# A change to a kernel

A Trainium2 kernel in raw Bass. Each change is traced through the code before it is run; then its result is given, and at the end why.

## The inputs

From the reference program:

~~~python
D_MODEL = 1024
BATCH = 1
SEQ = 1024
DEPTH = 1
DEC_BATCH = 8
DEC_SEQ = 8
PAST_LEN = 4096
PAGE_SIZE = 128
N_META = 16
N_HEADS = 8
QK_NOPE = 64
QK_ROPE = 32
QK_HEAD = QK_NOPE + QK_ROPE
V_HEAD = D_MODEL // N_HEADS
Q_LORA = 3 * D_MODEL // 8
KV_LORA = D_MODEL // 4
POOL_WIDTH = D_MODEL // 2
POOL_WINDOWS = (2, 4, 8, 16)
POOL_GROUPS = len(POOL_WINDOWS)
POOL_GROUP_WIDTH = POOL_WIDTH // POOL_GROUPS
POOL_GROUP_OUT = D_MODEL // POOL_GROUPS
POOL_STATE = max(POOL_WINDOWS) - 1
D_FF = 4 * D_MODEL
ROPE_BASE = 10000.0
EPS = 1e-6
Q_BLOCK = 128
SCALE = QK_HEAD ** -0.5
IN_WIDTHS = (POOL_WIDTH, Q_LORA, KV_LORA, QK_ROPE, 2 * D_MODEL)
D_IN = sum(IN_WIDTHS)
IN_SPLITS = tuple(int(s) for s in np.cumsum(IN_WIDTHS)[:-1])
kernel_name = "hybrid_pool_mla_decoder_step"
_drawn_inputs = setup_inputs
def setup_inputs(seed: int = 0) -> dict:
    key = jax.random.key(seed)
    ks = jax.random.split(key, 26)
    n_pages = PAST_LEN // PAGE_SIZE
    n_used = DEC_BATCH * n_pages
    n_phys = n_used + n_used // 4
    f32 = jnp.float32
    def nrm(k, shape, scale):
        return jax.random.normal(k, shape, f32) * scale
    def gain(k, n):
        return 1.0 + 0.1 * jax.random.normal(k, (n,), f32)
    page_table = jax.random.permutation(ks[5], n_phys)[:n_used].reshape(DEC_BATCH, n_pages).astype(jnp.int32)
    return {
        "x_prompt": nrm(ks[0], (BATCH, SEQ, D_MODEL), 1.0),
        "x_sample": nrm(ks[1], (DEC_BATCH, DEC_SEQ, D_MODEL), 1.0),
        "cache_kv_latent": nrm(ks[2], (n_phys, PAGE_SIZE, KV_LORA), 1.0),
        "cache_k_rope": nrm(ks[3], (n_phys, PAGE_SIZE, QK_ROPE), 1.0),
        "state_pool": nrm(ks[4], (DEC_BATCH, POOL_STATE, POOL_WIDTH), 1.0),
        "page_table": page_table,
        "meta_tokens": nrm(ks[6], (N_META, D_MODEL), 1.0),
        "g_attn": gain(ks[7], D_MODEL),
        "w_in": nrm(ks[8], (D_MODEL, D_IN), D_MODEL ** -0.5),
        "g_q_lat": gain(ks[9], Q_LORA),
        "w_uq": nrm(ks[10], (Q_LORA, N_HEADS * QK_HEAD), Q_LORA ** -0.5),
        "g_kv_lat": gain(ks[11], KV_LORA),
        "g_qn_nope": gain(ks[12], QK_NOPE),
        "g_qn_rope": gain(ks[13], QK_ROPE // 2),
        "w_uk": nrm(ks[14], (KV_LORA, N_HEADS, QK_NOPE), KV_LORA ** -0.5),
        "g_kn_nope": gain(ks[15], QK_NOPE),
        "g_kn_rope": gain(ks[16], QK_ROPE // 2),
        "w_uv": nrm(ks[17], (KV_LORA, N_HEADS, V_HEAD), KV_LORA ** -0.5),
        "w_pool_map": nrm(ks[18], (POOL_GROUPS, POOL_GROUP_WIDTH, POOL_GROUP_OUT), POOL_GROUP_WIDTH ** -0.5),
        "pool_scale": gain(ks[19], D_MODEL),
        "w_o": nrm(ks[20], (D_MODEL, D_MODEL), D_MODEL ** -0.5),
        "g_mlp": gain(ks[21], D_MODEL),
        "w_ff1": nrm(ks[22], (D_MODEL, D_FF), D_MODEL ** -0.5),
        "w_ff2": nrm(ks[23], (D_FF, D_MODEL), D_FF ** -0.5),
    }
def setup_inputs(seed=0):
    import zlib
    import numpy as np
    out = dict(_drawn_inputs(seed))
    spreads = {}
    factors = {'cache_kv_latent': 4.093,
     'cache_k_rope': 7.526,
     'g_q_lat': 8.0,
     'g_qn_nope': 8.0,
     'g_qn_rope': 8.0,
     'g_kn_nope': 8.0,
     'g_kn_rope': 8.0}
    for name, (base, spread) in spreads.items():
        noise = np.random.default_rng([zlib.crc32(name.encode()), seed]).standard_normal(out[name].shape)
        drawn = base * np.exp(spread * noise) if base else spread * noise
        out[name] = __import__('jax').numpy.asarray(drawn.astype(out[name].dtype))
    for name, factor in factors.items():
        out[name] = (out[name] * factor).astype(out[name].dtype)
    return out
~~~

## The kernel

This version passes the check below. Parts that the changes do not touch are left out, as marked.

~~~python
from contextlib import ExitStack
import numpy as np
import concourse.bass as bass
from concourse import mybir
from concourse.alu_op_type import AluOpType as ALU
ACT = mybir.ActivationFunctionType
F32 = mybir.dt.float32
F32R = mybir.dt.float32r
I32 = mybir.dt.int32
AX = mybir.AxisListType
RMAX = bass.bass_isa.ReduceOp.max
P = 128
D = 1024
KD = D // P
SEQ = 1024
# ... lines 16 to 19 left out
TS = NSEQ * NNEW
# ... lines 21 to 29 left out
FF = 4096
# ... lines 31 to 41 left out
EPS = 1e-6
NEG = -1e30
TOK = SEQ + TS
TOKM = TOK + META
FB = 256
# ... lines 47 to 57 left out
def allocator(nc, ctx):
    def sb(name, shape, dt=F32):
        return ctx.enter_context(nc.sbuf_tensor(name, list(shape), dt))
    def sem(name):
        return nc.alloc_semaphore(name)
    return sb, sem
def stage_allocator(nc, ctx):
    ctx.enter_context(nc.cleanup_on_exit())
    return allocator(nc, ctx)
def row(ap):
    return ap.rearrange("(a n) -> a n", a=1)
def col(ap):
    return ap.rearrange("(n a) -> n a", a=1)
def three_pass(nc, out, lh, ll, rh, rl, first, last):
    nc.tensor.matmul(out, lh, rh, start=first, stop=False)
    nc.tensor.matmul(out, lh, rl, start=False, stop=False)
    return nc.tensor.matmul(out, ll, rh, start=False, stop=last)
def f32(ap):
    return ap.bitcast(F32)
def load_constants(nc, A, C):
    with ExitStack() as ctx:
        sb, sem = stage_allocator(nc, ctx)
# ... lines 80 to 82 left out
        block = ctx.enter_context(nc.Block())
# ... lines 84 to 98 left out
        def _(pool):
            nc.gpsimd.memset(C["ident"][:], 0.0).then_inc(zeroed, 1)
            pool.wait_ge(zeroed, 1)
            nc.gpsimd.affine_select(out=C["ident"][:], in_=C["ident"][:], compare_op=ALU.not_equal, fill=1.0,
                                    base=0, pattern=[[-1, P]], channel_multiplier=1)
        @block.vector
        def _(dve):
            dve.wait_ge(const_in, 16 * 15)
            nc.vector.tensor_tensor(C["gqk"][:], gq[:, 0:1], gq[:, 1:2], ALU.mult)
            nc.vector.tensor_tensor(C["gqk_rope"][:], C["gr"][:, 0:1], C["gr"][:, 1:2], ALU.mult)
def front(nc, A, C, ps, tag, tiles, wlh, wll, w_uq, w_uk, cT, qT, kT, qk, ckr, WR):
    N = len(tiles)
    NP = min(2, N)
    with ExitStack() as ctx:
        sb, sem = stage_allocator(nc, ctx)
        n = lambda s: f"{tag}_{s}"
        x = sb(n("x"), [P, NP, D])
        xn = sb(n("xn"), [P, D])
        junk = sb(n("junk"), [P, D])
# ... lines 118 to 125 left out
        st = sb(n("st"), [P, N, 96])
        wraw = sb(n("wraw"), [P, WR, LAT])
        x_in = [sem(n(f"x_in{i}")) for i in range(2)]
        w_in = [sem(n(f"w_in{i}")) for i in range(WR)]
# ... lines 130 to 136 left out
        block = ctx.enter_context(nc.Block())
# ... lines 138 to 146 left out
        def _(sp):
            for i, (src, r, *_rest) in enumerate(tiles):
                wait_past(sp, s["xnd"], i - 1)
                sp.dma_start(x[0:r, i % 2, :], src).then_inc(x_in[i % 2], 16)
                if i == 0:
                    for k in range(KD):
                        wait_past(sp, wl_done, k - WR + 1)
                        sp.dma_start(wraw[:, k % WR, :], w_lat[:, k, :]).then_inc(w_in[k % WR], 16)
                    sp.dma_start(w_uq[:], A["w_uq"].rearrange("(k p) n -> p k n", p=P)).then_inc(uq_in, 16)
                    sp.dma_start(w_uk[:], A["w_uk"].rearrange("(k p) h d -> p k (h d)", p=P)).then_inc(uq_in, 16)
        @block.gpsimd
        def _(pool):
            for i, (_s, r, _t, _c, _q, c_out, kr_out) in enumerate(tiles):
                pool.wait_ge(s["ropek"], i + 1)
                pool.dma_start(c_out, ckr[0:r, i % 2, 0:KV]).then_inc(out_done[i % 2], 16)
                pool.dma_start(kr_out, ckr[0:r, i % 2, KV:KV + ROPE]).then_inc(out_done[i % 2], 16)
            for j in range(2):
                if N > j:
                    pool.wait_ge(out_done[j], 32 * ((N - j + 1) // 2))
# ... lines 166 to 421 left out
        sb, sem = stage_allocator(nc, ctx)
# ... lines 423 to 432 left out
        block = ctx.enter_context(nc.Block())
        qt_view = lambda s, rc: B["qt"][:, :, rc, s, :].rearrange("p b (h q) -> p b h q", h=H)
        @block.gpsimd
        def _(pool):
            nc.gpsimd.memset(mask[:], 0.0).then_inc(zeroed, 1)
            nc.gpsimd.memset(f32(B["qrz"][:]), 0.0).then_inc(zeroed, 1)
            pool.wait_ge(zeroed, 2)
            nc.gpsimd.affine_select(out=mask[:], in_=mask[:], compare_op=ALU.is_ge, fill=NEG, base=0,
                                    pattern=[[0, H], [1, NNEW]], channel_multiplier=-1).then_inc(masked, 1)
# ... lines 442 to 520 left out
def sample_attention(nc, A, C, ps, B):
    HQ = H * NNEW
    with ExitStack() as ctx:
        sb, sem = stage_allocator(nc, ctx)
# ... lines 525 to 533 left out
        ss = sb("ss", [P, 2, GP * H])
        var = sb("var", [P, 2, GP * H])
        sd = sb("sd", [P, 2, GP * H])
# ... lines 537 to 546 left out
        low = sb("low", [P, 2, GP * HQ])
        group_in = [sem(f"group_in{k}") for k in range(RING)]
        S = {k: sem("sa_" + k) for k in (
            "transposed", "hi", "lo", "kn", "sq", "ssq", "scored", "low", "summed", "krsq", "krss", "krv", "var", "sd", "rinv",
            "scaled", "newcopied", "lmax", "gmax", "shifted", "exp", "prob_hi",
            "prob_lo", "const", "c_hi", "c_lo", "ctx", "ctx_copied", "folded", "rden", "ctxn")}
        block = ctx.enter_context(nc.Block())
# ... lines 554 to 557 left out
            def load(k, lap, g):
                for j in range(GP):
                    page = nc.sync.value_load(C["pages"][0:1, bass.ds(g * GP + j, 1)], min_val=0, max_val=n_phys - 1)
                    sp.dma_start(c_ring[:, k, j, :], cache[bass.ds(page, 1), :, :].rearrange("a p n -> p (a n)")
                                 ).then_inc(group_in[k], 16)
                    sp.dma_start(kr_ring[:, k, j, :], krope[bass.ds(page, 1), :, :].rearrange("a p n -> p (a n)")
                                 ).then_inc(group_in[k], 16)
# ... lines 565 to 570 left out
        def steps(emit):
            def program(eng):
                if emit is pe_step:
                    eng.wait_ge(S["const"], 3)
                for g in range(RING):
                    emit(eng, g, g, 0, lambda x, g=g: 0 <= g - x, True)
                with eng.Fori(1, NG // RING) as lap:
                    for k in range(RING):
                        emit(eng, k, lap * RING + k, lap, lambda x: True, True)
                for g in range(NG, NG + LAG + 1):
                    emit(eng, g % RING, g, g // RING, lambda x, g=g: g - x < NG, False)
            return program
# ... lines 583 to 596 left out
                def high(j):
                    return nc.tensor.matmul(ps[:, 7, 0:KV + 2], prob_hl[:, gi * GP + j].rearrange("p s n -> p (s n)"),
                                            ch[:, kc % 2, j, :], start=gi == 0 and j == 0, stop=gi == GS - 1 and j == GP - 1)
                def low(j):
                    nc.tensor.matmul(ps[0:HQ, 7, 0:KV + 2], prob_hl[:, gi * GP + j, 0, :], cl[:, kc % 2, j, :],
                                     start=False, stop=False)
# ... lines 603 to 615 left out
                        nc.tensor.transpose(ps[:, rc, j * P:(j + 1) * P], c_ring[:, k, j, rc * P:(rc + 1) * P], C["ident"][:])
# ... lines 617 to 796 left out
        def _(dve):
            for j, (t, a, b, value) in enumerate(((ch, KV, KV + 1, 1.0), (ch, KV + 1, KV + 2, 0.0), (cl, KV, KV + 2, 0.0))):
                nc.vector.memset(f32(t[:, :, :, a:b]), value).then_inc(S["const"], 1)
            steps(dve_step)(dve)
# ... lines 801 to 803 left out
        sb, sem = stage_allocator(nc, ctx)
        ctxT = sb("ctxT", [P, 2, NSEQ, H, NNEW])
        uv_in, tp, tc, op = sem("sv_uv"), sem("sv_tp"), sem("sv_tc"), sem("sv_op")
        block = ctx.enter_context(nc.Block())
        @block.sync
        def _(sp):
            sp.dma_start(w_uv[:], A["w_uv"].rearrange("(k p) h d -> p k (h d)", p=P)).then_inc(uv_in, 16)
# ... lines 811 to 825 left out
        def _(dve):
            for rc in range(2):
                dve.wait_ge(tp, rc + 1)
                nc.vector.tensor_copy(ctxT[:, rc].rearrange("p b h q -> p (b h q)"), ps[:, rc, :]).then_inc(tc, 1)
            dve.wait_ge(op, 1)
            nc.vector.tensor_copy(oT8[:].rearrange("p h n -> p (h n)"), ps[:, 2, :])
# ... lines 832 to 856 left out
    side_in, side = {}, []
# ... lines 858 to 871 left out
        sb, sem = stage_allocator(nc, ctx)
# ... lines 873 to 886 left out
        w_in, row_in = sem("pa_w_in"), sem("pa_row_in")
        S = {k: sem("pa_" + k) for k in ("late0", "late", "const", "c_hi", "c_lo", "w_hi", "w_lo", "qk_hi", "k_lo", "q_lo",
                                         "side", "side_read", "v_hi", "top", "ntop", "row_hi", "row_lo",
                                         "scores", "exp", "p_hi", "p_lo", "pv", "rden", "out")}
        block = ctx.enter_context(nc.Block())
# ... lines 892 to 899 left out
        def _(pool):
            nc.gpsimd.memset(late[:], 0.0).then_inc(S["late0"], 1)
            pool.wait_ge(S["late0"], 1)
            nc.gpsimd.affine_select(out=late[:], in_=late[:], compare_op=ALU.is_ge, fill=NEG, base=0,
                                    pattern=[[1, P]], channel_multiplier=-1).then_inc(S["late"], 1)
            for h in range(H):
                src, hi, lo = sources(h)[0]
                pool.wait_ge(S["qk_hi"], 2 * h + 1)
                nc.gpsimd.tensor_tensor(lo[0:QK, h % 2, :], src, f32(hi[0:QK, h % 2, :]),
                                        ALU.subtract).then_inc(S["q_lo"], 1)
        @block.sync
        def _(sp):
            for rc in range(2):
                if rc:
                    sp.wait_ge(S["w_lo"], rc)
                sp.dma_start(w_raw, A["w_uv"].rearrange("(k p) h d -> p k (h d)", p=P)[:, rc, :]).then_inc(w_in, 16)
            for h in range(H):
                sp.wait_ge(S["row_lo"], h + 1)
                sp.dma_start(f32(qh[QK:QK + 1, h % 2, :]), f32(ntop_h[:])).then_inc(row_in, 16)
                sp.dma_start(f32(ql[QK:QK + 1, h % 2, :]), f32(ntop_l[:])).then_inc(row_in, 16)
# ... lines 920 to 957 left out
            nc.vector.tensor_copy(ident_r[:], C["ident"][:]).then_inc(S["const"], 1)
# ... lines 959 to 1059 left out
                        last = nc.tensor.transpose(ps[0:SEQ // P, n % 2, 0:P], ntop[:], C["ident"][:])
# ... lines 1061 to 1089 left out
def norm_transpose(nc, C, ps, tag, tiles, gain, load_gain, dst_h, dst_l, ahead):
    N = len(tiles)
    with ExitStack() as ctx:
        sb, sem = stage_allocator(nc, ctx)
        ring = sb(tag + "_x", [P, 4, D]) if tiles[0][1] is None else None
        xn = sb(tag + "_xn", [P, 2, D])
        junk = sb(tag + "_junk", [P, D])
        st = sb(tag + "_st", [P, N, 4])
        x_in = [sem(f"{tag}_in{i}") for i in range(4)]
        g_in, ahead_in = sem(tag + "_g"), sem(tag + "_ahead")
        S = {k: sem(f"{tag}_{k}") for k in ("ss", "var", "sd", "r", "xn", "tp", "hi", "lo")}
        block = ctx.enter_context(nc.Block())
# ... lines 1102 to 1106 left out
        src = lambda i: ring[:, i % 4, :] if ring is not None else tiles[i][1]
# ... lines 1108 to 1120 left out
        def _(act):
            for i in range(-1, N + 1):
                if i + 1 < N:
# ... lines 1124 to 1128 left out
                    nc.scalar.activation(junk[0:r, :], src(i + 1)[0:r, :], ACT.Square,
                                         accum_out=st[0:r, i + 1, 0:1]).then_inc(S["ss"], 1)
# ... lines 1131 to 1134 left out
                if i >= 1:
                    j = i - 1
                    r, c0 = tiles[j][2:]
# ... lines 1138 to 1143 left out
        def _(dve):
            if load_gain is not None:
                dve.wait_ge(g_in, 16)
            for i in range(-1, N + 1):
# ... lines 1148 to 1161 left out
                if i >= 1:
                    j = i - 1
                    r, c0 = tiles[j][2:]
# ... lines 1165 to 1187 left out
def merge_pieces(A, sb):
    M = {"raw": sb("m_raw", [P, 2, KD, P]), "wpm": sb("wpm", [P, 4, 256]), "pscale": sb("pscale", [P, 8]),
         "prev": sb("prev", [NSEQ * STATE, POOL])}
    w_all = A["w_in"].rearrange("(k p) n -> p k n", p=P)
    first = [(M["raw"][:, c], w_all[:, :, at:at + P]) for c, at in enumerate(merge_chunks()[:2])]
# ... lines 1193 to 1196 left out
def merge(nc, A, C, ps, xh, xl, oT, y, M):
    NB = 3
    groups_m = [(368 * i, 368 * (i + 1)) for i in range(3)]
    groups = [(0, 368), (368, 736), (736, TOK)]
    with ExitStack() as ctx:
        sb, sem = stage_allocator(nc, ctx)
        raw, wpm, pscale, prev = M["raw"], M["wpm"], M["pscale"], M["prev"]
        wh = sb("m_wh", [P, 2, KD, P], F32R)
        wl = sb("m_wl", [P, 2, KD, P], F32R)
# ... lines 1206 to 1211 left out
        tail = sb("tail", [P, 2, POOL])
        w_in = [sem(f"m_w{i}") for i in range(2)]
        S = {k: sem("m_" + k) for k in ("wh", "wl", "proj", "up", "uc", "prevp", "prevc", "pool_d", "chain", "sig",
                                        "poolp", "gp", "ga", "out", "tailp", "tailc", "tailo")}
        block = ctx.enter_context(nc.Block())
# ... lines 1217 to 1220 left out
        def _(sp):
            for c in range(2, NCH):
                sp.wait_ge(S["wl"], c - 1)
                sp.dma_start(raw[:, c % 2], w_all[:, :, cols[c]:cols[c] + P]).then_inc(w_in[c % 2], 16)
            sp.dma_start(y["state_s"][:, 0:STATE - NNEW, :], A["state_pool"][:, NNEW:STATE, :]).then_inc(S["tailo"], 16)
            sp.wait_ge(S["tailc"], 2)
            sp.dma_start(y["state_p"][0], tail[0:STATE, 0, :]).then_inc(S["tailo"], 16)
            for b in range(NSEQ):
                sp.dma_start(y["state_s"][b, STATE - NNEW:STATE, :], tail[NNEW * b:NNEW * (b + 1), 1, :]).then_inc(S["tailo"], 16)
            sp.wait_ge(S["tailo"], 16 * (2 + NSEQ))
# ... lines 1231 to 1264 left out
                        last = nc.tensor.transpose(ps[0:STATE, 6, g * P:(g + 1) * P], uP[:, g, TP - STATE:TP], C["ident"][:])
# ... lines 1266 to 1278 left out
        def _(act):
# ... lines 1280 to 1286 left out
            nc.scalar.activation(uS[:, :, :, 0:STATE],
                                 ps[:, 6, 0:480].rearrange("p (g b s) -> p g b s", g=4, b=NSEQ), ACT.Copy).then_inc(S["prevc"], 1)
            split(1)
            for c in range(NCH):
                b0 = NB * (c % 2)
                act.wait_ge(S["proj"], c + 1)
                if c < 4:
# ... lines 1294 to 1299 left out
                    nc.scalar.activation(uP[:, c, 0:META], ps[:, b0 + 2, TOK - 736:TOKM - 736], ACT.Copy).then_inc(S["uc"], 1)
# ... lines 1301 to 1312 left out
        def _(dve):
# ... lines 1314 to 1318 left out
            def split(c):
                dve.wait_ge(S["wh"], c + 1)
                nc.vector.tensor_tensor(wl[:, c % 2], raw[:, c % 2], f32(wh[:, c % 2]), ALU.subtract).then_inc(S["wl"], 1)
            def window(u, t, lo, out, g, shape):
                src, w, n = u, 1, shape
                cut = (lambda ap, a, b: ap[:, a:b]) if len(u.shape) == 2 else (lambda ap, a, b: ap[:, :, a:b])
                for s in range(g + 1):
                    dst = t[s % 2]
                    link(nc.vector.tensor_tensor(cut(dst, 2 * w - 1, n), cut(src, 2 * w - 1, n), cut(src, w - 1, n - w),
                                                 ALU.add))
                    src, w = dst, 2 * w
                nc.vector.scalar_tensor_tensor(out=out, in0=cut(src, lo, n), scalar=1.0 / w, in1=cut(u, lo, n),
                                               op0=ALU.mult, op1=ALU.subtract).then_inc(S["pool_d"], 1)
# ... lines 1332 to 1342 left out
            for k in range(2):
                dve.wait_ge(S["tailp"], k + 1)
                r = (STATE, TS)[k]
                nc.vector.tensor_copy(tail[0:r, k, :], ps[0:r, 6 + k, :]).then_inc(S["tailc"], 1)
            for j in range(KD):
                if 6 + 2 * j < NCH:
                    split(6 + 2 * j)
                for b, (lo, hi) in enumerate(groups):
                    i = 3 * j + b
                    dve.wait_ge(S["sig"], 2 * j + 1)
                    dve.wait_ge(S["poolp"], i + 1)
                    nc.vector.scalar_tensor_tensor(out=gate[:, 0, lo:hi], in0=ps[:, 6 + i % 2, 0:hi - lo],
                                                   scalar=pscale[:, j:j + 1], in1=gate[:, 0, lo:hi],
                                                   op0=ALU.mult, op1=ALU.mult).then_inc(S["gp"], 1)
                dve.wait_ge(S["sig"], 2 * j + 2)
                nc.vector.tensor_tensor(oT[:, j, :], oT[:, j, :], gate[:, 1, :], ALU.mult).then_inc(S["ga"], 1)
                dve.wait_ge(S["ga"], 2 * j + 1)
                dve.wait_ge(S["gp"], 3 * j + 3)
# ... lines 1361 to 1509 stand in the diff
                pe.wait_ge(S["w2l"], fb + 1)
                pe.wait_ge(S["zl"], 2 * t - 4)
                for i, (tile, half) in enumerate(pieces[n]):
# ... lines 1513 to 1518 stand in the diff
                            last = three_pass(nc, ps[:, bank, :], zh[:, par, a, tc:tc + P], zl[:, par, a, tc:tc + P],
                                              w2h[:, a, out], w2l[:, a, out], a == 0, a == 1)
                    else:
                        both = [zh[:, par, a, tc:tc + 2 * TS] for a in range(2)]
                        nc.tensor.matmul(ps[:, bank, :], both[0], w2h[:, 0, out], start=True, stop=False)
                        for a in range(2):
# ... lines 1525 to 1545 stand in the diff
                for a in range(2):
                    act.wait_ge(S["p1"], 2 * t + (a - 3))
# ... lines 1548 to 1571 stand in the diff
                        nc.vector.tensor_tensor(zh[:, par, a, w:w + TS], z[:, a, w - TS:w], f32(zh[:, par, a, w - TS:w]),
                                                ALU.subtract).then_inc(S["side"], 1)
                        w = w - TS
                        dve.wait_ge(S["side"], side_count(lap, k, a))
                    nc.vector.tensor_tensor(zl[:, par, a, 0:w], z[:, a, 0:w], f32(zh[:, par, a, 0:w]),
                                            ALU.subtract).then_inc(S["zl"], 1)
                    w = width[n]
            if valid(3):
                n = (k - 3) % NGR
                for i, (tile, half) in enumerate(pieces[n]):
                    bank = 4 + (6 * ((k - 3) % LAP) + i) % 4
# ... lines 1583 to 1596 stand in the diff
        ps = whole.enter_context(nc.psum_tensor("ps", [P, 8, 512], F32))
        C = {
            "ident": sb("ident", [P, P]), "rope": sb("rope", [P, INNER_ROPE_TILES * 64]),
            "g_attn": sb("g_attn_b", [P, D]), "g_ql": sb("g_ql_b", [P, QL]), "g_kv": sb("g_kv_b", [P, KV]),
            "gqk": sb("gqk", [QK, 1]), "gr": sb("gr", [ROPE, 2]), "gqk_rope": sb("gqk_rope", [ROPE, 1]),
            "pages": sb("pages", [1, NSEQ * NPAGE], I32),
        }
        load_constants(nc, A, C)
        oT8 = sb("oT8", [P, H, TS])
        xs = A["x_sample"].rearrange("b q n -> (b q) n")
        with ExitStack() as ctx:
            sb, _sem = allocator(nc, ctx)
# ... lines 1609 to 1614 left out
            with ExitStack() as inner:
                sbi, _sem = allocator(nc, inner)
# ... lines 1617 to 1620 left out
                with ExitStack() as weights:
                    sbw, _sem = allocator(nc, weights)
# ... lines 1623 to 1628 left out
            with nc.sbuf_tensor("s_w_uv", [P, 2, D], F32) as w_uv:
                sample_values(nc, A, C, ps, B, w_uv, oT8)
        with ExitStack() as rest:
            sb, _sem = allocator(nc, rest)
            oT = sb("oT", [P, H, TOK])
            xp = A["x_prompt"].rearrange("b (t p) n -> (b t) p n", p=P)
            with ExitStack() as ctx:
                sb, _sem = allocator(nc, ctx)
                cT = sb("p_cT", [P, 2, TP])
                qT, kT = oT, sb("p_kT", [QK, H, TP])
                with ExitStack() as inner:
                    sbi, _sem = allocator(nc, inner)
# ... lines 1641 to 1649 left out
            with nc.Block() as block:
                @block.vector
                def _(dve):
                    nc.vector.tensor_copy(oT[:, :, SEQ:TOK], oT8[:])
            with ExitStack() as ctx:
                sb, _sem = allocator(nc, ctx)
                xh, xl = sb("xh", [P, KD, TOKM], F32R), sb("xl", [P, KD, TOKM], F32R)
                tiles = [([(0, P, xp[t])], None, P, P * t) for t in range(8)]
                tiles.append(([(0, TS, xs), (TS, TS + META, A["meta_tokens"])], None, TS + META, SEQ))
# ... lines 1659 to 1678 stand in the diff
_OUTS = [("y_p", (1, SEQ, D)), ("y_s", (NSEQ, NNEW, D)), ("c_p", (1, TP, KV)), ("kr_p", (1, TP, ROPE)),
         ("state_p", (1, STATE, POOL)), ("c_s", (TS, KV)), ("kr_s", (TS, ROPE)), ("state_s", (NSEQ, STATE, POOL))]
def kernel(**inputs):
    import concourse.bacc as bacc
    from concourse.bass_utils import run_bass_kernel_spmd
    nc = bacc.Bacc("TRN2", target_bir_lowering=False, num_devices=1)
    arrays, A, y = {}, {}, {}
    for name in _INS:
        a = np.ascontiguousarray(inputs[name])
        arrays["in_" + name] = a
        A[name] = nc.dram_tensor("in_" + name, a.shape, mybir.dt.from_np(a.dtype), kind="ExternalInput").ap()
    table = rope_table()
    arrays["rope_table"] = table
    A["rope_table"] = nc.dram_tensor("rope_table", table.shape, F32, kind="ExternalInput").ap()
# ... lines 1693 to 1700 left out
~~~

## The check

Each version is built for the chip and then run in the instruction-level simulator with its race detector on. The run must end, and the outputs must be finite and agree with the reference within bounds. A version can fail by a data race, a semaphore race, a deadlock, NaN or inf, wrong values, a read of memory that it has not written, or a refusal by the build. The simulator fills memory that was never written with NaN and refuses most reads of bytes that still belong to an earlier tile.

## Change 1, to the kernel above

~~~diff
--- before.py
+++ after.py
@@ -1361,149 +1361,149 @@
                 nc.vector.tensor_tensor(oT[:, j, :], oT[:, j, :], gate[:, 0, :], ALU.add).then_inc(S["ga"], 1)
                 if 7 + 2 * j < NCH:
                     split(7 + 2 * j)
-def output_projection(nc, A, ps, m, h, x_into_h):
+def tail(nc, A, C, ps, m, x_tiles, results):
+    NF = FF // FB
+    NGR = 3
+    LAP = 2 * NGR
+    NS = NF * NGR
+    NT = 9
+    groups = [(0, (0, 1, 2)), (384, (3, 4, 5)), (768, (6, 7, 8))]
+    width = [384, 384, TOK - 768]
+    pieces = [[(t, hf) for t in g for hf in range(2)] for _c, g in groups]
     tiles = [(t, P) for t in range(8)] + [(8, TS)]
     with ExitStack() as ctx:
         sb, sem = stage_allocator(nc, ctx)
         mh = sb("mh", [P, KD, TOK], F32R)
         ml = sb("ml", [P, KD, TOK], F32R)
-        raw = sb("o_raw", [P, 4, 512])
-        wh = sb("o_wh", [P, 2, KD, 512], F32R)
-        wl = sb("o_wl", [P, 2, KD, 512], F32R)
-        w_in = [sem(f"o_w{i}") for i in range(4)]
-        x_in = sem("o_x")
-        S = {k: sem("o_" + k) for k in ("mh", "ml", "wh", "wl", "p", "h")}
+        w1h = sb("f_w1h", [P, 2, KD, FB], F32R)
+        w1l = sb("f_w1l", [P, 2, KD, FB], F32R)
+        late_h = sb("f_late_h", [P, KD * 512], F32R)
+        late_l = sb("f_late_l", [P, KD * 512], F32R)
+        raw1 = sb("f_raw1", [P, KD, FB])
+        raw2 = sb("f_raw2", [P, 2, D])
+        h8 = sb("h8", [P, D])
+        xn0 = sb("f_xn", [P, D])
+        st = sb("f_st", [P, NT, 4])
+        o_raw = raw1[:].rearrange("p k f -> p (k f)").rearrange("p (a n) -> p a n", a=4)
+        woh = [w1h[:].rearrange("p a k f -> p (a k f)").rearrange("p (k n) -> p k n", k=KD),
+               late_h[:].rearrange("p (k n) -> p k n", k=KD)]
+        wol = [w1l[:].rearrange("p a k f -> p (a k f)").rearrange("p (k n) -> p k n", k=KD),
+               late_l[:].rearrange("p (k n) -> p k n", k=KD)]
+        w2h = late_h[:, 0:2 * D].rearrange("p (a n) -> p a n", a=2)
+        w2l = late_l[:, 0:2 * D].rearrange("p (a n) -> p a n", a=2)
+        zh = late_h[:, 2 * D:2 * D + 4 * 384].rearrange("p (b a n) -> p b a n", b=2, a=2)
+        zl = late_l[:, 2 * D:2 * D + 4 * 384].rearrange("p (b a n) -> p b a n", b=2, a=2)
+        z = sb("f_z", [P, 2, 384])
+        junk = raw2[:, 0, :]
+        xn = [xn0[:], raw2[:, 1, :]]
+        halves = raw1[0:TS].rearrange("p k f -> p (k f)")[:, 0:D]
+        h07 = m[:].rearrange("p h n -> p (h n)")[:, 0:8 * D].rearrange("p (t n) -> p t n", n=D)
+        h = [h07[:, t, :] for t in range(8)] + [h8[:]]
+        gain = C["g_attn"]
+        in_o = [sem(f"o_w{i}") for i in range(4)]
+        x_in = [sem(f"o_x{t}") for t in range(NT)]
+        g_in = sem("o_gain")
+        in1, in2, stored = sem("f_in1"), sem("f_in2"), sem("f_stored")
+        folded_in, folded = sem("f_folded_in"), sem("f_folded")
+        S = {k: sem("f_" + k) for k in ("mh", "ml", "woh", "wol", "p", "h", "h8z", "ss", "var", "sd", "r", "xn", "tp", "hi",
+                                        "lo", "w1h", "w1l", "w2h", "w2l", "p1", "relu", "z", "zh", "side", "zl", "p2", "y")}
         block = ctx.enter_context(nc.Block())
         w_o = A["w_o"].rearrange("(k p) n -> p k n", p=P)
+        w1 = A["w_ff1"].rearrange("(k p) f -> p k f", p=P)
+        w2 = A["w_ff2"].rearrange("(c p) n -> p c n", p=P)
         @block.sync
         def _(sp):
-            for half in range(2):
-                for k in range(KD):
-                    i = KD * half + k
-                    if i >= 4:
-                        sp.wait_ge(S["wl"], i - 3)
-                    sp.dma_start(raw[:, i % 4, :], w_o[:, k, 512 * half:512 * half + 512]).then_inc(w_in[i % 4], 16)
+            for i in range(2 * KD):
+                half, k = i // KD, i % KD
+                if i >= 4:
+                    sp.wait_ge(S["wol"], i - 3)
+                sp.dma_start(o_raw[:, i % 4, :], w_o[:, k, 512 * half:512 * half + 512]).then_inc(in_o[i % 4], 16)
+                if i == 4:
+                    sp.dma_start(gain[:], row(A["g_mlp"]).broadcast_to([P, D])).then_inc(g_in, 16)
+            sp.wait_ge(S["wol"], 2 * KD)
+            sp.dma_start(raw1[:], w1[:, :, 0:FB]).then_inc(in1, 16)
+            sp.wait_ge(S["ss"], NT)
+            sp.wait_ge(S["tp"], 2 * (NT - 1))
+            sp.dma_start(raw2[:], w2[:, 0:2, :]).then_inc(in2, 16)
+            with sp.Fori(1, NF) as fb:
+                sp.wait_ge(S["w1l"], fb)
+                sp.dma_start(raw1[:], w1[:, :, bass.ds(fb * FB, FB)]).then_inc(in1, 16)
+                sp.wait_ge(S["w2l"], fb)
+                sp.dma_start(raw2[:], w2[:, bass.ds(fb * 2, 2), :]).then_inc(in2, 16)
+            for n, (dst, t0, t1) in enumerate(results[:NGR]):
+                sp.wait_ge(S["y"], 6 * (NS - NGR) + 6 * (n + 1))
+                if n == NGR - 1:
+                    sp.wait_ge(S["w1l"], NF)
+                    sp.dma_start(halves, h8[TS:2 * TS, :]).then_inc(folded_in, 16)
+                sp.dma_start(dst, h07[:, t0:t1, :]).then_inc(stored, 16)
+            sp.wait_ge(folded, 1)
+            sp.dma_start(results[NGR][0], h8[0:TS, :]).then_inc(stored, 16)
+            sp.wait_ge(stored, 16 * len(results))
         @block.gpsimd
         def _(pool):
-            nc.gpsimd.memset(h[8][TS:P, :], 0.0)
-            pool.wait_ge(S["ml"], KD)
-            for dst, src in x_into_h:
-                pool.dma_start(dst, src).then_inc(x_in, 16)
-        @block.scalar
-        def _(act):
-            for half in range(2):
-                for k in range(KD):
-                    i = KD * half + k
-                    if not half:
-                        nc.scalar.activation(mh[:, k, :], m[:, k, :], ACT.Copy).then_inc(S["mh"], 1)
-                    act.wait_ge(w_in[i % 4], 16 * (i // 4 + 1))
-                    nc.scalar.activation(wh[:, half, k, :], raw[:, i % 4, :], ACT.Copy).then_inc(S["wh"], 1)
-        @block.vector
-        def _(dve):
-            for half in range(2):
-                for k in range(KD):
-                    i = KD * half + k
-                    if not half:
-                        dve.wait_ge(S["mh"], k + 1)
-                        nc.vector.tensor_tensor(ml[:, k, :], m[:, k, :], f32(mh[:, k, :]), ALU.subtract).then_inc(S["ml"], 1)
-                    dve.wait_ge(S["wh"], i + 1)
-                    nc.vector.tensor_tensor(wl[:, half, k, :], raw[:, i % 4, :], f32(wh[:, half, k, :]),
-                                            ALU.subtract).then_inc(S["wl"], 1)
-            dve.wait_ge(x_in, 16 * 2)
-            for half in range(2):
-                for i, (t, r) in enumerate(tiles):
-                    n = 9 * half + i
-                    dve.wait_ge(S["p"], n + 1)
-                    part = h[t][0:r, 512 * half:512 * half + 512]
-                    nc.vector.tensor_tensor(part, part, ps[0:r, n % 8, :], ALU.add).then_inc(S["h"], 1)
-        @block.tensor
-        def _(pe):
-            for half in range(2):
-                for i, (t, r) in enumerate(tiles):
-                    n = 9 * half + i
-                    if n >= 8:
-                        pe.wait_ge(S["h"], n - 7)
-                    for k in range(KD):
-                        if i == 0:
-                            pe.wait_ge(S["wl"], KD * half + k + 1)
-                            if not half:
-                                pe.wait_ge(S["ml"], k + 1)
-                        last = three_pass(nc, ps[0:r, n % 8, :], mh[:, k, P * t:P * t + r], ml[:, k, P * t:P * t + r],
-                                          wh[:, half, k, :], wl[:, half, k, :], k == 0, k == KD - 1)
-                    last.then_inc(S["p"], 1)
-def mlp_pieces(nc, A, sb):
-    raw = sb("f_raw1", [P, KD, FB]), sb("f_raw2", [P, 2, D])
-    w1 = A["w_ff1"].rearrange("(k p) f -> p k f", p=P)
-    w2 = A["w_ff2"].rearrange("(c p) n -> p c n", p=P)
-    return raw, [(raw[0][:], w1[:, :, 0:FB]), (raw[1][:], w2[:, 0:2, :])]
-def mlp(nc, A, ps, xh, xl, h, raw, results):
-    NF = FF // FB
-    NGR = 3
-    LAP = 2 * NGR
-    groups = [(0, (0, 1, 2)), (384, (3, 4, 5)), (768, (6, 7, 8))]
-    width = [384, 384, TOK - 768]
-    pieces = [[(t, hf) for t in g for hf in range(2)] for _c, g in groups]
-    with ExitStack() as ctx:
-        sb, sem = stage_allocator(nc, ctx)
-        raw1, raw2 = raw
-        w1h = sb("f_w1h", [P, 2, KD, FB], F32R)
-        w1l = sb("f_w1l", [P, 2, KD, FB], F32R)
-        w2h = sb("f_w2h", [P, 2, D], F32R)
-        w2l = sb("f_w2l", [P, 2, D], F32R)
-        z = sb("f_z", [P, 2, 384])
-        zh = sb("f_zh", [P, 2, 2, 384], F32R)
-        zl = sb("f_zl", [P, 2, 2, 384], F32R)
-        in1, in2, stored = sem("f_in1"), sem("f_in2"), sem("f_stored")
-        halves = sb("f_halves", [TS, D])
-        folded_in, folded = sem("f_folded_in"), sem("f_folded")
-        S = {k: sem("f_" + k) for k in ("w1h", "w1l", "w2h", "w2l", "p1", "relu", "z", "zh", "side", "zl", "p2", "y")}
-        block = ctx.enter_context(nc.Block())
-        w1 = A["w_ff1"].rearrange("(k p) f -> p k f", p=P)
-        w2 = A["w_ff2"].rearrange("(c p) n -> p c n", p=P)
-        NS = NF * NGR
-        @block.sync
-        def _(sp):
-            def load(fb):
-                sp.dma_start(raw1[:], w1[:, :, bass.ds(fb * FB, FB)]).then_inc(in1, 16)
-                return sp.dma_start(raw2[:], w2[:, bass.ds(fb * 2, 2), :])
-            with sp.Fori(1, NF) as fb:
-                sp.wait_ge(S["w1l"], fb)
-                sp.wait_ge(S["w2l"], fb)
-                load(fb).then_inc(in2, 16)
-            for n, (dst, src) in enumerate(results[:NGR]):
-                sp.wait_ge(S["y"], 6 * (NS - NGR) + 6 * (n + 1))
-                if n == NGR - 1:
-                    sp.dma_start(halves[:], h[8][TS:2 * TS, :]).then_inc(folded_in, 16)
-                sp.dma_start(dst, src).then_inc(stored, 16)
-            sp.wait_ge(folded, 1)
-            sp.dma_start(*results[NGR]).then_inc(stored, 16)
-            sp.wait_ge(stored, 16 * len(results))
-        def steps(emit):
-            def program(eng):
-                for t in range(LAP):
-                    emit(eng, t, t, 0, lambda x, t=t: 0 <= t - x, True)
-                with eng.Fori(1, NS // LAP) as lap:
-                    for k in range(LAP):
-                        emit(eng, k, lap * LAP + k, lap, lambda x: True, True)
-                for t in range(NS, NS + 3):
-                    emit(eng, t % LAP, t, t // LAP, lambda x, t=t: t - x < NS, False)
-            return program
+            nc.gpsimd.memset(h8[TS:P, :], 0.0).then_inc(S["h8z"], 1)
+            pool.dma_start(h8[0:TS, :], x_tiles[8]).then_inc(x_in[8], 16)
+            for t in range(8):
+                pool.wait_ge(S["ml"], t + 1)
+                pool.dma_start(h[t], x_tiles[t]).then_inc(x_in[t], 16)
+        def steps(emit, eng):
+            for t in range(LAP):
+                emit(eng, t, t, 0, lambda x, t=t: 0 <= t - x, True)
+            with eng.Fori(1, NS // LAP) as lap:
+                for k in range(LAP):
+                    emit(eng, k, lap * LAP + k, lap, lambda x: True, True)
+            for t in range(NS, NS + 3):
+                emit(eng, t % LAP, t, t // LAP, lambda x, t=t: t - x < NS, False)
         def side_count(lap, k, a):
             return 4 * lap + (2 * ((k - 2) // NGR) + a + 1)
+        def square(t):
+            r = tiles[t][1]
+            nc.scalar.wait_ge(S["h"], NT + t + 1)
+            nc.scalar.activation(junk[0:r, :], h[t][0:r, :], ACT.Square, accum_out=st[0:r, t, 0:1]).then_inc(S["ss"], 1)
+            nc.scalar.wait_ge(S["var"], t + 1)
+            nc.scalar.activation(st[0:r, t, 2:3], st[0:r, t, 1:2], ACT.Sqrt).then_inc(S["sd"], 1)
+        def turned(t, half):
+            bank = 6 if t == NT - 1 else 2 * (t % 2)
+            return ps[:, bank + half, :].rearrange("p (a b) -> p a b", b=P)[:, :, 0:tiles[t][1]]
+        def columns(x, t, half):
+            return x[:, 4 * half:4 * half + 4, P * t:P * t + tiles[t][1]]
+        def high(t):
+            for half in range(2):
+                nc.scalar.wait_ge(S["tp"], 2 * t + half + 1)
+                nc.scalar.activation(columns(mh, t, half), turned(t, half), ACT.Copy).then_inc(S["hi"], 1)
+        def low(t):
+            for half in range(2):
+                nc.vector.wait_ge(S["hi"], 2 * t + half + 1)
+                nc.vector.tensor_tensor(columns(ml, t, half), turned(t, half), f32(columns(mh, t, half)),
+                                        ALU.subtract).then_inc(S["lo"], 1)
+        def transpose_tile(pe, t):
+            r = tiles[t][1]
+            pe.wait_ge(S["xn"], t + 1)
+            if 2 <= t < NT - 1:
+                pe.wait_ge(S["lo"], 2 * (t - 1))
+            for k in range(KD):
+                last = nc.tensor.transpose(turned(t, k // 4)[:, k % 4, :], xn[t % 2][0:r, k * P:(k + 1) * P],
+                                           C["ident"][0:r, 0:r])
+                if k % 4 == 3:
+                    last.then_inc(S["tp"], 1)
         def pe_step(pe, k, t, lap, valid, more):
             if valid(2):
                 n, par, wp = (k - 2) % NGR, k % 2, ((k - 2) % LAP) // NGR
                 fb = lap * 2 + (k - 2) // NGR
                 pe.wait_ge(S["w1l"], fb + 1)
+                if not valid(5):
+                    pe.wait_ge(S["lo"], (14, 16, 18)[n])
                 c0, w = groups[n][0], width[n]
                 for a in range(2):
                     if valid(4):
                         pe.wait_ge(S["relu"], 2 * t + (a - 7))
                     for kk in range(KD):
                         last = three_pass(nc, ps[:, 2 * par + a, 0:w], w1h[:, wp, kk, a * P:(a + 1) * P],
-                                          w1l[:, wp, kk, a * P:(a + 1) * P], xh[:, kk, c0:c0 + w], xl[:, kk, c0:c0 + w],
+                                          w1l[:, wp, kk, a * P:(a + 1) * P], mh[:, kk, c0:c0 + w], ml[:, kk, c0:c0 + w],
                                           kk == 0, kk == KD - 1)
                     last.then_inc(S["p1"], 1)
+                    if not valid(3) and a == 0:
+                        transpose_tile(pe, NT - 1)
             if valid(3):
                 n, par, wp = (k - 3) % NGR, (k + 1) % 2, ((k - 3) % LAP) // NGR
                 fb = lap * 2 + (k - 3) // NGR
@@ -1513,6 +1513,10 @@
                     bank = 4 + (6 * ((k - 3) % LAP) + i) % 4
                     if valid(4) or i >= 4:
                         pe.wait_ge(S["y"], 6 * t + (i - 21))
+                    elif i == 0:
+                        pe.wait_ge(S["h"], 2 * NT)
+                    elif i == 2:
+                        pe.wait_ge(S["lo"], 2 * NT)
                     tc, out = (tile % NGR) * P, slice(512 * half, 512 * half + 512)
                     if tile < 8:
                         for a in range(2):
@@ -1525,21 +1529,21 @@
                             nc.tensor.matmul(ps[0:TS, bank, :], both[a][:, 0:TS], w2l[:, a, out], start=False, stop=False)
                         last = nc.tensor.matmul(ps[:, bank, :], both[1], w2h[:, 1, out], start=False, stop=True)
                     last.then_inc(S["p2"], 1)
+        def w1_high(act, k, fb):
+            act.wait_ge(in1, 16 * (fb + 1))
+            nc.scalar.activation(w1h[:, k // NGR], raw1[:], ACT.Copy).then_inc(S["w1h"], 1)
         def act_step(act, k, t, lap, valid, more):
             if k % NGR == 0 and valid(3):
                 fb = lap * 2 + (k // NGR - 1)
-                if valid(6):
-                    act.wait_ge(in2, 16 * fb)
+                act.wait_ge(in2, 16 * (fb + 1))
                 if valid(6):
                     act.wait_ge(S["p2"], 18 * fb)
-                nc.scalar.activation(w2h[:], raw2[:], ACT.Copy).then_inc(S["w2h"], 1)
-            if more and k % NGR == 1:
+                nc.scalar.activation(w2h, raw2[:], ACT.Copy).then_inc(S["w2h"], 1)
+            if more and k % NGR == 1 and valid(2):
                 fb = lap * 2 + k // NGR
-                if valid(2):
-                    act.wait_ge(in1, 16 * fb)
                 if valid(6):
                     act.wait_ge(S["p1"], 6 * fb - 6)
-                nc.scalar.activation(w1h[:, k // NGR], raw1[:], ACT.Copy).then_inc(S["w1h"], 1)
+                w1_high(act, k, fb)
             if valid(2):
                 n, par = (k - 2) % NGR, k % 2
                 w = width[n]
@@ -1548,24 +1552,30 @@
                     if valid(3):
                         act.wait_ge(S["zl"], 2 * t + (a - 5))
                     nc.scalar.activation(z[:, a, 0:w], ps[:, 2 * par + a, 0:w], ACT.Relu).then_inc(S["relu"], 1)
+                    if not valid(3) and a == 0:
+                        high(NT - 1)
                 for a in range(2):
                     act.wait_ge(S["z"], 2 * t + (a - 3))
                     if valid(4):
                         act.wait_ge(S["p2"], 6 * t - 18)
                     nc.scalar.activation(zh[:, par, a, 0:w], z[:, a, 0:w], ACT.Copy).then_inc(S["zh"], 1)
+        def w1_low(dve, k, fb):
+            dve.wait_ge(S["w1h"], fb + 1)
+            nc.vector.tensor_tensor(w1l[:, k // NGR], raw1[:], f32(w1h[:, k // NGR]), ALU.subtract).then_inc(S["w1l"], 1)
         def dve_step(dve, k, t, lap, valid, more):
             if k % NGR == 0 and valid(3):
                 dve.wait_ge(S["w2h"], lap * 2 + k // NGR)
-                nc.vector.tensor_tensor(w2l[:], raw2[:], f32(w2h[:]), ALU.subtract).then_inc(S["w2l"], 1)
-            if more and k % NGR == 1:
-                dve.wait_ge(S["w1h"], lap * 2 + (k // NGR + 1))
-                nc.vector.tensor_tensor(w1l[:, k // NGR], raw1[:], f32(w1h[:, k // NGR]), ALU.subtract).then_inc(S["w1l"], 1)
+                nc.vector.tensor_tensor(w2l, raw2[:], f32(w2h), ALU.subtract).then_inc(S["w2l"], 1)
+            if more and k % NGR == 1 and valid(2):
+                w1_low(dve, k, lap * 2 + k // NGR)
             if valid(2):
                 n, par = (k - 2) % NGR, k % 2
                 w = width[n]
                 for a in range(2):
                     dve.wait_ge(S["relu"], 2 * t + (a - 3))
                     nc.vector.tensor_tensor(z[:, a, 0:w], z[:, a, 0:w], z[:, a, 0:w], ALU.mult).then_inc(S["z"], 1)
+                    if not valid(3) and a == 0:
+                        low(NT - 1)
                 for a in range(2):
                     dve.wait_ge(S["zh"], 2 * t + (a - 3))
                     if n == NGR - 1:
@@ -1583,14 +1593,85 @@
                     part = h[tile][:, 512 * half:512 * half + 512]
                     dve.wait_ge(S["p2"], 6 * t + (i - 17))
                     nc.vector.tensor_tensor(part, part, ps[:, bank, :], ALU.add).then_inc(S["y"], 1)
-        block.tensor(steps(pe_step))
-        block.scalar(steps(act_step))
+        @block.tensor
+        def _(pe):
+            for n in range(2 * NT):
+                half, i = n // NT, n % NT
+                t, r = tiles[i]
+                bank = 4 + n % 4 if half else n % 8
+                if half:
+                    pe.wait_ge(S["h"], n - 3)
+                elif n >= 8:
+                    pe.wait_ge(S["h"], n - 7)
+                for k in range(KD):
+                    if i == 0:
+                        pe.wait_ge(S["wol"], KD * half + k + 1)
+                        if not half:
+                            pe.wait_ge(S["ml"], k + 1)
+                    last = three_pass(nc, ps[0:r, bank, :], mh[:, k, P * t:P * t + r], ml[:, k, P * t:P * t + r],
+                                      woh[half][:, k, :], wol[half][:, k, :], k == 0, k == KD - 1)
+                last.then_inc(S["p"], 1)
+                if half and i >= 1:
+                    transpose_tile(pe, i - 1)
+            steps(pe_step, pe)
+        @block.scalar
+        def _(act):
+            for i in range(2 * KD):
+                half, k = i // KD, i % KD
+                if not half:
+                    nc.scalar.activation(mh[:, k, :], m[:, k, :], ACT.Copy).then_inc(S["mh"], 1)
+                act.wait_ge(in_o[i % 4], 16 * (i // 4 + 1))
+                nc.scalar.activation(woh[half][:, k, :], o_raw[:, i % 4, :], ACT.Copy).then_inc(S["woh"], 1)
+            for t in range(NT):
+                square(t)
+                if t >= 1:
+                    high(t - 1)
+                if t == 3:
+                    w1_high(act, 1, 0)
+            act.wait_ge(S["p"], 2 * NT)
+            steps(act_step, act)
         @block.vector
         def _(dve):
-            steps(dve_step)(dve)
+            def add(n):
+                half, (t, r) = n // NT, tiles[n % NT]
+                bank = 4 + n % 4 if half else n % 8
+                dve.wait_ge(S["p"], n + 1)
+                part = h[t][0:r, 512 * half:512 * half + 512]
+                nc.vector.tensor_tensor(part, part, ps[0:r, bank, :], ALU.add).then_inc(S["h"], 1)
+            for k in range(KD):
+                dve.wait_ge(S["mh"], k + 1)
+                nc.vector.tensor_tensor(ml[:, k, :], m[:, k, :], f32(mh[:, k, :]), ALU.subtract).then_inc(S["ml"], 1)
+                dve.wait_ge(S["woh"], k + 1)
+                nc.vector.tensor_tensor(wol[0][:, k, :], o_raw[:, k % 4, :], f32(woh[0][:, k, :]), ALU.subtract).then_inc(S["wol"], 1)
+            for n in range(NT):
+                if n < KD:
+                    i = KD + n
+                    dve.wait_ge(S["woh"], i + 1)
+                    nc.vector.tensor_tensor(wol[1][:, n, :], o_raw[:, i % 4, :], f32(woh[1][:, n, :]), ALU.subtract).then_inc(S["wol"], 1)
+                dve.wait_ge(x_in[n], 16)
+                add(n)
+            dve.wait_ge(g_in, 16)
+            dve.wait_ge(S["h8z"], 1)
+            for t in range(NT):
+                r = tiles[t][1]
+                add(NT + t)
+                dve.wait_ge(S["ss"], t + 1)
+                nc.vector.tensor_scalar(st[0:r, t, 1:2], st[0:r, t, 0:1], 1.0 / D, EPS, ALU.mult, ALU.add).then_inc(S["var"], 1)
+                dve.wait_ge(S["sd"], t + 1)
+                nc.vector.reciprocal(st[0:r, t, 3:4], st[0:r, t, 2:3]).then_inc(S["r"], 1)
+                dve.wait_ge(S["r"], t + 1)
+                if t >= 2:
+                    dve.wait_ge(S["tp"], 2 * (t - 1))
+                nc.vector.scalar_tensor_tensor(out=xn[t % 2][0:r, :], in0=h[t][0:r, :], scalar=st[0:r, t, 3:4],
+                                               in1=gain[0:r, :], op0=ALU.mult, op1=ALU.mult).then_inc(S["xn"], 1)
+                if t >= 1:
+                    low(t - 1)
+                if t == 3:
+                    w1_low(dve, 1, 0)
+            steps(dve_step, dve)
             dve.wait_ge(folded_in, 16)
             dve.wait_ge(S["y"], 6 * NS)
-            nc.vector.tensor_tensor(h[8][0:TS, :], h[8][0:TS, :], halves[:], ALU.add).then_inc(folded, 1)
+            nc.vector.tensor_tensor(h8[0:TS, :], h8[0:TS, :], halves, ALU.add).then_inc(folded, 1)
 def program(nc, A, y):
     with ExitStack() as whole:
         sb, _sem = allocator(nc, whole)
@@ -1659,20 +1740,10 @@
                 M, first = merge_pieces(A, sb)
                 norm_transpose(nc, C, ps, "nx", tiles, C["g_attn"], None, xh, xl, first)
                 merge(nc, A, C, ps, xh, xl, oT, y, M)
-            with ExitStack() as ctx:
-                sb, _sem = allocator(nc, ctx)
-                h07 = oT[:].rearrange("p h n -> p (h n)")[:, 0:8 * D].rearrange("p (t n) -> p t n", n=D)
-                h8 = sb("h8", [P, D])
-                h = [h07[:, t, :] for t in range(8)] + [h8[:]]
-                output_projection(nc, A, ps, oT, h, [(h07, A["x_prompt"].rearrange("b (t p) n -> p (b t) n", p=P)),
-                                                     (h8[0:TS, :], xs)])
-                hh, hl = sb("hh", [P, KD, TOK], F32R), sb("hl", [P, KD, TOK], F32R)
-                tiles = [(None, h[t], P, P * t) for t in range(8)] + [(None, h[8], TS, SEQ)]
-                raw, first = mlp_pieces(nc, A, sb)
-                norm_transpose(nc, C, ps, "nh", tiles, C["g_attn"], A["g_mlp"], hh, hl, first)
-                y_p = y["y_p"].rearrange("b (t p) n -> p (b t) n", p=P)
-                mlp(nc, A, ps, hh, hl, h, raw, [(y_p[:, 0:3, :], h07[:, 0:3, :]), (y_p[:, 3:6, :], h07[:, 3:6, :]),
-                                           (y_p[:, 6:8, :], h07[:, 6:8, :]), (y["y_s"].rearrange("b q n -> (b q) n"), h8[0:TS, :])])
+            y_p = y["y_p"].rearrange("b (t p) n -> p (b t) n", p=P)
+            tail(nc, A, C, ps, oT, [xp[t] for t in range(8)] + [xs],
+                 [(y_p[:, 0:3, :], 0, 3), (y_p[:, 3:6, :], 3, 6), (y_p[:, 6:8, :], 6, 8),
+                  (y["y_s"].rearrange("b q n -> (b q) n"),)])
 _INS = ["x_prompt", "x_sample", "cache_kv_latent", "cache_k_rope", "state_pool", "page_table", "meta_tokens", "g_attn",
         "w_in", "g_q_lat", "w_uq", "g_kv_lat", "g_qn_nope", "g_qn_rope", "w_uk", "g_kn_nope", "g_kn_rope", "w_uv",
         "w_pool_map", "pool_scale", "w_o", "g_mlp", "w_ff1", "w_ff2"]
~~~

### Trace

1. The diff, hunk by hunk.
 - Hunk 1 merges `output_projection`, the second `norm_transpose` and `mlp` into `tail`. `o_raw` and `halves` are views of `raw1`. `woh[0]`/`wol[0]` are `w1h`/`w1l`. `woh[1]`/`wol[1]` are `late_h`/`late_l`, which later hold `w2h`, `zh`, `w2l`, `zl`. `junk` and `xn[1]` are the halves of `raw2`, and `h07` is `m`. The normalised input goes back into `mh`/`ml`. SP and Pool programs are rewritten.
 - `pe_step` gains waits on `lo` and the transpose of tile 8. The next hunk adds waits on `h` and `lo` before banks 4 to 7.
 - `act_step`/`dve_step` skip w1 block 0 (done early), change the `in1`/`in2` counts, and take `high(8)`/`low(8)`.
 - The engine programs are inlined, and `program` calls `tail`.

2. View sizes. `raw1` has 8·256 = 2048 words, which is 4·512. `w1h` has 2·8·256 = 4096, which is 8·512. In `late_h`, w2 takes 0..2047 and `zh` takes 2048..3583, out of 4096. `both` ends at 256+128 = 384. All fit.

3. Space in bytes per partition.
 - `mh`+`ml` 69632, `w1h`+`w1l` 32768, `late` pair 32768, `raw1`+`raw2` 16384, `h8`+`xn0` 8192, `st` 144, `z` 3072: 162960.
 - With `oT` 34816: 197776. Constants without rope: ident 512, gains 4096+1536+1024, pages 1024, `oT8` 2048, small ones 16: 10256. Total 208032.
 - The Trainium skill's SBUF page gives about 208 KiB usable. That leaves about 4800 for rope at 256 per tile, about 18 tiles. `INNER_ROPE_TILES` is left out. The prompt needs 1040/128, so 9 tiles, and the sample one more; ten would be 2560, which leaves about 2200 less padding. Nothing printed shows an overflow.

4. Does x land on unread `m`? `h[t]` is words 1024t..1024t+1023, and `m[:, k]` is 1088k..1088k+1087. So `h[t]` touches only k = t-1 and k = t. Pool does `wait_ge(S["ml"], t + 1)`, and `ml` k follows `mh` k. For t=7, words 7168..8191 lie in k=6,7 and `ml`≥8 covers them. Closed. `h8[TS:P]` is set by the memset, and DVE waits for `h8z` before any full-height add.

5. W_o ring. Load i waits `wol`≥i-3: i=4 waits 1, i=15 waits 12. Slot i-4 has then been read by ACT (`woh`) and DVE. The per-slot counts `16 * (i // 4 + 1)` match, with one transfer in flight per slot. Every x tile has its own semaphore. DVE's second loop needs `p`≥n+1, while PE's half 0 needs only `wol`≤8, `ml`≤8 and, at n=8, `h`≥1. No cycle.

6. Projection banks. Half 0 uses 0..7 then 0. Half 1 uses `4 + n % 4`: n=9..17 gives 5,6,7,4,5,6,7,4,5. n=9 waits `h`≥6, so add 5 has read bank 5. n=12 waits `h`≥9, so add 4 has read bank 4. n=13 waits `h`≥10, so add 9 has read bank 5. n=17 waits 14, so add 13 has read it. Closed.

7. Transpose banks are 0,1 for even tiles and 2,3 for odd. T=0 waits `xn`≥1, which follows add 9 and hence all of half 0. T=2 waits `lo`≥2; T=7 waits `lo`≥12, so tile 5 is split. `low` waits `hi`, so both readers of the bank are done. `tp` rises twice per tile. `xn[t % 2]` is rewritten only after `tp`≥2(t-1), which is tile t-2 read.

8. May ACT overwrite `mh` while the half 1 matmuls still read it? `columns(mh, t, half)` is only columns 128t onward. Their last projection reader is n=9+t. `high(t)` waits `tp` of tile t, which needs `xn` t+1, which needs add 9+t, which waited `p`. Matmuls n>9+t read other columns. Closed by that chain, and the same for `ml`.

9. Deadlock in the overlap, at t=5. DVE add 14 needs PE n=14, placed after T=3; T=3 needs `xn`≥4 and `lo`≥4, both from DVE trips up to 3. ACT's `square(5)` needs `h`≥15 and `var`≥6. DVE then needs `ss`, `sd` and `tp`≥8 (T=3). `low(4)` needs `hi`≥10, from T=4, which PE issues after n=14 and which needs `xn`≥5. All are earlier. At t=8: `tp`≥14 is T=6, and `low(7)` needs T=7 after n=17. It runs through.

10. Same-engine reads. DVE writes `h[t]` in add 9+t and reads it for `xn`; between them it waits for `ss`, and ACT waited `h`≥10+t. The reciprocal is followed by a wait on `r`. ACT's `junk` writes are separated by `var`. The DRAIN warning is thus met by semaphores.

11. Early w1 block 0. SP loads `raw1` after `wol`≥16, so `o_raw` is dead. ACT writes `w1h[:, 0]` at t=3 after `h`≥13, beyond all half 0 matmuls that read `woh[0]`. DVE writes `w1l[:, 0]` after add 12. Block 1 goes to slot 1 at step 4 with `in1`≥32, the first trip of the SP loop after `w1l`≥1. Block 2 at t=7 waits `p1`≥6, which is block 0's six. Block 15 comes at lap 7, k=4. `w1l` totals 16.

12. `raw2`. SP waits `ss`≥9 (last `junk` write) and `tp`≥16 (tile 7, last user of `xn[1]`); tile 8 uses `xn0`. ACT step 3 waits `in2`≥16. It overwrites `woh[1]`, whose readers ended at `p`≥18, awaited before `steps`. DVE passed add 17 before writing `late_l`. Block 1 at t=6 waits `in2`≥32 and `p2`≥18. Block 15 at t=48 waits 256, and 16 loads were issued.

13. Junction, t=2. PE waits `w1l`≥1 and `lo`≥14: tiles 0..2 are ready, and tile 6 has left banks 0,1. After a=0 it transposes tile 8 into banks 6,7; `xn`≥9 means adds 14 and 15 have left them. ACT does relu a=0 (`p1`≥1), then `high(8)`; DVE squares a=0, then does `low(8)`. PE's a=1 needs neither. Could relu a=1 block the DVE? ACT reaches it after `high(8)`, and PE supplies `p1`≥2. No cycle. `not valid(3)` holds only at t=2: it is false in the loop, and at t=50 47<48 makes `valid(3)` true.

14. t=3: `lo`≥16 frees banks 2,3. The second part uses 4,5,6,7,4,5: i=0 waits `h`≥18, i=2 waits `lo`≥18, and i=4,5 wait `y`≥1,2. t=4: `lo`≥18 gives tile 8 to group 2, and `relu`≥1,2 frees banks 0,1. Later steps have the ordinary waits, since `valid(5)` holds.

15. y_p stores wait `y`≥276, 282, 288. `halves` overwrites `raw1` after `w1l`≥16, whose subtraction also followed the ACT read. DVE waits `folded_in` and `y`≥288, then adds on partitions 0..63. The y_s store waits `folded`, and `stored` totals 64 for four transfers. `gain` is reloaded after the previous stage, and DVE waits `g_in`≥16.

16. Weighing. No ordering, bank or value fault was found. The riskiest access is `high`/`low` rewriting `mh`/`ml` under the running second half, closed by `pe.wait_ge(S["xn"], t + 1)` behind add 9+t. What remains open is the unseen rope size and whether the build accepts the reused views. The forecast is a pass.

Verdict before the run: it passes the check (chance of passing: 86 in 100).

### Result

The version passed the check. It also gave the right result on a Trainium2 chip.

## Why change 1 passed

A near version failed with a semaphore race:

~~~text
SemaphoreRace: DVE (I-18981) waits for semaphore $104 o_x0 >= 32, which can be met by Pool (I-16691) (incremented it to 16), Pool (I-16693) (incremented it to 32) and also by Pool (I-16701) (incremented it to 64), Pool (I-16705) (incremented it to 80): on hardware the wait may pass after either.
~~~

From that version to this one:

~~~diff
--- before.py
+++ after.py
@@ -1402,5 +1402,5 @@
         gain = C["g_attn"]
         in_o = [sem(f"o_w{i}") for i in range(4)]
-        x_in = [sem(f"o_x{i}") for i in range(2)]
+        x_in = [sem(f"o_x{t}") for t in range(NT)]
         g_in = sem("o_gain")
         in1, in2, stored = sem("f_in1"), sem("f_in2"), sem("f_stored")
@@ -1443,8 +1443,8 @@
         def _(pool):
             nc.gpsimd.memset(h8[TS:P, :], 0.0).then_inc(S["h8z"], 1)
-            pool.dma_start(h8[0:TS, :], x_tiles[8]).then_inc(x_in[0], 16)
+            pool.dma_start(h8[0:TS, :], x_tiles[8]).then_inc(x_in[8], 16)
             for t in range(8):
                 pool.wait_ge(S["ml"], t + 1)
-                pool.dma_start(h[t], x_tiles[t]).then_inc(x_in[t % 2], 16)
+                pool.dma_start(h[t], x_tiles[t]).then_inc(x_in[t], 16)
         def steps(emit, eng):
             for t in range(LAP):
@@ -1649,5 +1649,5 @@
                     dve.wait_ge(S["woh"], i + 1)
                     nc.vector.tensor_tensor(wol[1][:, n, :], o_raw[:, i % 4, :], f32(woh[1][:, n, :]), ALU.subtract).then_inc(S["wol"], 1)
-                dve.wait_ge(x_in[n % 2], 16 * (n // 2 + 1 + (n % 2 == 0 and n < 8)))
+                dve.wait_ge(x_in[n], 16)
                 add(n)
             dve.wait_ge(g_in, 16)
~~~

Pool issues nine x loads, and none of its waits is for a load. Its only gate is `pool.wait_ge(S["ml"], t + 1)`, and DVE's first loop brings `ml` to 8 before the first add, so all nine may be in flight when DVE waits. In this version each load raises its own `x_in[t]` once, and `dve.wait_ge(x_in[n], 16)` can be met only by tile n.

In the near version `x_in[0]` took five loads: `h8`, then tiles 0, 2, 4 and 6, reaching 80. For n = 0 the wait was 16·(0 + 1 + 1) = 32, meant as `h8` plus tile 0. The message names the increments to 16 and 32 as meeting it, and also those to 64 and 80. By program order the last two are likely tiles 4 and 6. DVE could then add into `h[0]` before tile 0 had landed.

The deciding rule is in the message, and the Trainium skill's page on DMA agrees: loads in flight together must not share a semaphore on which a wait counts only some of them, unless the others are ordered after the wait or after the loads it counts, because engine completions of a later load can fill the count of an earlier one.

The trace in hindsight. The forecast was right. Step 5 touches the deciding point, "Every x tile has its own semaphore", but does not say why sharing would fail; step 4 shows that `ml` alone gates Pool. Step 16 ranks the rewriting of `mh`/`ml` as riskiest instead.

Step 7 is false for one tile: "Transpose banks are 0,1 for even tiles" omits tile 8, which `turned` puts in banks 6 and 7; step 13 has it right.

The recount confirms 208032 bytes before rope, about 4800 left, and the junction waits `lo` 14, 16, 18. Step 3 rested on a guess at `INNER_ROPE_TILES`, left out. The pass settles that doubt and that the build accepts the reused views; the chip run also gave the right result.

To carry over. When several loads are issued ahead with no wait for their completion between them, check that each has its own semaphore, or that every load on a shared one that a wait does not count is ordered after the wait or after the loads it counts; otherwise a prefix count over loads in flight identifies no particular load.
